# A change to a kernel

A Trainium2 kernel in raw Bass for eight cores. Each change is traced through the code before it is run; then its result is given, and at the end why.

## The inputs

From the reference program:

~~~python
D_MODEL = 1024
BATCH = 8
SEQ = 2048
DEPTH = 4
N_MIXERS = 2
N_A = (DEPTH + 1) // 2
N_B = DEPTH // 2
CONV_WIDTH = 31
POOL_WINDOWS = (2, 4, 8, 16)
N_POOL_GROUPS = len(POOL_WINDOWS)
POOL_GROUP = D_MODEL // N_POOL_GROUPS
D_FF = int(math.ceil(8 * D_MODEL / 3 / 256) * 256)
DN_ALPHA = float((2 * DEPTH) ** 0.25)
DN_BETA = float((8 * DEPTH) ** -0.25)
LN_EPS = 1e-5
kernel_name = "hybrid_conformer_conv_multiscale_pool_deepnorm"
def setup_inputs(seed: int = 0) -> dict:
    key = jax.random.key(seed)
    ks = jax.random.split(key, 24)
    f32 = jnp.float32
    D, C = D_MODEL, POOL_GROUP
    nrm = lambda k, shape, s: (jax.random.normal(k, shape, f32) * s).astype(f32)
    return {
        "x": nrm(ks[0], (BATCH, SEQ, D), 1.0),
        "a_w_in": nrm(ks[1], (N_A, D, 2 * D), D ** -0.5),
        "a_b_in": nrm(ks[2], (N_A, 2 * D), 0.01),
        "a_w_dw": nrm(ks[3], (N_A, CONV_WIDTH, 1, D), CONV_WIDTH ** -0.5),
        "a_b_dw": nrm(ks[4], (N_A, D), 0.01),
        "a_ln_g": 1.0 + nrm(ks[5], (N_A, D), 0.01),
        "a_ln_b": nrm(ks[6], (N_A, D), 0.01),
        "a_w_out": nrm(ks[7], (N_A, D, D), DN_BETA * D ** -0.5),
        "a_b_out": nrm(ks[8], (N_A, D), 0.01),
        "p_w": nrm(ks[9], (N_B, N_POOL_GROUPS, C, C), DN_BETA * C ** -0.5),
        "p_b": nrm(ks[10], (N_B, N_POOL_GROUPS, C), 0.01),
        "p_scale": 1.0 + nrm(ks[11], (N_B, D), 0.01),
        "ffn_w_gate": nrm(ks[12], (DEPTH, D, D_FF), D ** -0.5),
        "ffn_w_up": nrm(ks[13], (DEPTH, D, D_FF), D ** -0.5),
        "ffn_w_down": nrm(ks[14], (DEPTH, D_FF, D), DN_BETA * D_FF ** -0.5),
        "ln1_g": 1.0 + nrm(ks[15], (DEPTH, D), 0.01),
        "ln1_b": nrm(ks[16], (DEPTH, D), 0.01),
        "ln2_g": 1.0 + nrm(ks[17], (DEPTH, D), 0.01),
        "ln2_b": nrm(ks[18], (DEPTH, D), 0.01),
    }
~~~

## The kernel

This version passes the check below. Parts that the changes do not touch are left out, as marked.

~~~python
import contextlib
import numpy as np
import concourse.bass as bass
import concourse.mybir as mybir
from concourse.bass_utils import run_bass_kernel_spmd
F32 = mybir.dt.float32
BF16 = mybir.dt.bfloat16
AF = mybir.ActivationFunctionType
ALU = mybir.AluOpType
D = 1024
SEQ = 2048
NB = 8
DEPTH = 4
DFF = 2816
NJ = DFF // 128
HJ = NJ // 2
KW = 31
ALPHA = float((2 * DEPTH) ** 0.25)
EPS = 1e-5
NT = 512
NP = 2 * NT
# ... lines 22 to 28 stand in the diff
POOL_W = (2, 4, 8, 16)
SELF_WIN = 1000000000
class Sched:
    ENGS = ("pe", "act", "dve", "pool", "sp")
    DMA_LAT = 4.0
    DMA_RATE = 280.0e3
    SEM_LAT = 0.3
    TABLE = 1.28
    SLACK = {"pe": 0.25, "act": 0.1, "dve": 0.1, "pool": 0.0, "sp": 0.0}
    def __init__(self):
# ... lines 39 to 41 left out
        self.last_w = {}
        self.readers = {}
# ... lines 44 to 46 left out
        self.boost = 0.0
    def op(self, eng, fn, reads=(), writes=(), dma=None, dur=0.7, size=0, boost=0.0, table=None, lat=0.0):
        self.items.append((eng, fn, tuple(reads), tuple(writes), dma, dur, size, boost + self.boost, table, lat))
    def plan(self):
        n = len(self.items)
        preds = [set() for _ in range(n)]
        last_w, readers = {}, {}
        for i, it in enumerate(self.items):
# ... lines 55 to 74 left out
        for i in range(n - 1, -1, -1):
            it = self.items[i]
            tail = 0.0
            for s in succs[i]:
                same = self.items[s][0] == it[0] and it[4] is None
# ... lines 80 to 90 left out
        table = None
        order = []
        self.when = [0.0] * n
        while len(order) < n:
# ... lines 95 to 110 left out
            if it[8] is not None:
                if it[8] != table:
                    fin += self.TABLE
                table = it[8]
# ... lines 115 to 118 left out
            for s in succs[i]:
                same = self.items[s][0] == e and it[4] is None
                ready[s] = max(ready[s], fin + (0.0 if same else self.SEM_LAT))
# ... lines 122 to 124 left out
        self.order = order
        for i in order:
            self.commit(self.items[i])
    def commit(self, item):
        eng, fn, reads, writes, dma = item[:5]
        idx = len(self.ops[eng])
        deps = []
        for r in reads:
            if r in self.last_w:
                deps.append(self.last_w[r])
        for w in writes:
            if w in self.last_w:
                deps.append(self.last_w[w])
            deps.extend(self.readers.get(w, ()))
        need = {}
        for (sk, val, peng, pidx, pdma) in deps:
            if (not pdma) and peng == eng and dma is None:
                if pidx < idx - SELF_WIN or eng == "pe":
                    continue
            if self.seen[eng].get(sk, 0) >= val:
                continue
            if need.get(sk, 0) < val:
                need[sk] = val
        for sk, val in need.items():
            self.seen[eng][sk] = val
        if dma is None:
# ... lines 151 to 153 left out
        else:
            self.semkeys.add(dma)
            self.dcnt[dma] = self.dcnt.get(dma, 0) + 1
            tick = (dma, 16 * self.dcnt[dma], eng, idx, True)
            inc = (dma, 16)
# ... lines 159 to 165 left out
    def final_wait(self, eng, keys):
        need = {}
        for k in keys:
            t = self.last_w.get(k)
            cands = list(self.readers.get(k, ()))
            if t is not None:
                cands.append(t)
            for (sk, val, *_r) in cands:
                if need.get(sk, 0) < val:
                    need[sk] = val
        self.ops[eng].append((list(need.items()), None, None))
def _columns():
    at = {}
    n = 0
    def add(name, width):
        nonlocal n
        at[name] = n
        n += width
    add("g1", 8 * DEPTH)
# ... lines 185 to 199 stand in the diff
    at["raw"] = n
    for l in range(2):
        add(f"hb{l}", 16)
        add(f"sa{l}", 8)
    add("ag1", 8 * DEPTH)
    add("ab1", 8 * DEPTH)
    add("ag2", 8 * DEPTH)
    add("ab2", 8 * DEPTH)
    at["end"] = n
    return at
COL = _columns()
def build(layers):
    nc = bass.Bass("TRN2", target_bir_lowering=False)
    def dram(name, shape, kind="ExternalInput", dt=F32):
        return nc.dram_tensor(name, list(shape), dt, kind=kind).ap()
# ... lines 215 to 226 stand in the diff
        def sb(name, shape, dt=F32):
            return es.enter_context(nc.sbuf_tensor("sb_" + name, list(shape), dt))
        R = sb("R", [128, 8, SEQ])
        xT = sb("xT", [128, 2, 8, NP], BF16)
# ... lines 231 to 237 stand in the diff
        lnS = sb("lnS", [128, 2, NT])
        lnQ = sb("lnQ", [128, 2, NT])
        lnX = sb("lnX", [128, 2, NT])
        sgF = sb("sgF", [128, 2, NT])
# ... lines 242 to 247 stand in the diff
        Yb = Y[:].bitcast(BF16)
# ... lines 249 to 255 stand in the diff
            return cst[:, o:o + n]
        def RK(c, q, part=None):
            if q < 3:
                return [("R", c, q)]
            return [("R", c, q, p) for p in ((0, 1) if part is None else (part,))]
        def rq(c, q):
            return R[:, c, q * NT:(q + 1) * NT]
        PE_MM = 0.218
        DV = 0.72
        BOOST = 1000.0
        EVICT = 5000.0
# ... lines 267 to 274 stand in the diff
                                                  op0=ALU.mult),
                 reads=[("C0",)], writes=[("CD", name)], dur=0.2, boost=9 * BOOST)
        def consts():
            for l in range(2):
                derive(f"hb{l}", 16, f"bin{l}", 0.5)
                derive(f"sa{l}", 8, f"scale{l}", 1.0 / ALPHA)
            for k in ("1", "2"):
                derive("ag" + k, 8 * DEPTH, "g" + k, ALPHA)
                derive("ab" + k, 8 * DEPTH, "b" + k, ALPHA)
            S.op("dve", lambda e: e.tensor_tensor(out=col("ab2", 8, 8), in0=col("ab2", 8, 8),
                                                  in1=col("bout1", 0, 8), op=ALU.add),
                 reads=[("C0",), ("CD", "ab2")], writes=[("CD", "ab2")], dur=0.2, boost=8 * BOOST)
            for l in range(2):
                o = 16 * l
                S.op("dve", lambda e, l=l: e.tensor_tensor(out=fx[:, 0, 8 * l:8 * l + 8],
                                                           in0=col(f"scale{l}", 0, 8),
                                                           in1=col(f"pb{l}", 0, 8), op=ALU.mult),
                     reads=[("C0",)], writes=[("FX", 0)], dur=0.2, boost=8 * BOOST)
# ... lines 293 to 296 left out
        def flip(k, n=2):
            v = flips.get(k, 0)
            flips[k] = v + 1
            return v % n
        class Ring:
# ... lines 302 to 305 left out
            def load(self, after=()):
                if self.loaded >= len(self.seq):
                    return
                slot = self.loaded % self.depth
                ap, width = self.seq[self.loaded][1:]
                self.loaded += 1
                S.op("pool", lambda e: e.dma_start(out=self.buf[:, slot, 0:width], in_=ap), reads=after,
                     writes=[(self.name, slot)], dma=f"d_{self.name}{slot}", dur=0.6, size=128 * width * 4,
                     boost=EVICT if self.name == "WF" else 0.0)
            def get(self, tag):
                assert self.seq[self.asked][0] == tag, (self.seq[self.asked][0], tag)
                slot = self.asked % self.depth
                self.asked += 1
                return slot
        order = []
        for L in layers:
# ... lines 322 to 325 left out
        for pr, L in order:
# ... lines 327 to 335 left out
        for pr, L in order:
# ... lines 337 to 354 left out
        hT32 = hT[:].bitcast(F32)
        def sums(st):
            if st in (0, 1):
                return (lnS[:, st, :], lnQ[:, st, :], [("LS", st, 0), ("LS", st, 1)], [("LQ", st, 0), ("LQ", st, 1)])
            if st == 2:
                return (hT32[:, 8, :], hT32[:, 9, :], [("HT", 8, 0), ("HT", 8, 1)], [("HT", 9, 0), ("HT", 9, 1)])
            p = st[1]
            return (lnS[:, 1, p * NH:(p + 1) * NH], lnQ[:, 1, p * NH:(p + 1) * NH], [("LS", 1, p)], [("LQ", 1, p)])
        def width(st):
            return NH if isinstance(st, tuple) else NT
        def tt(n):
            return DV if n == NT else 0.42
        def ln_acc(st, c, z, zkeys, z_first=None):
            s_, q_, sk, qk = sums(st)
            n = width(st)
            if c == 0:
                S.op("act", lambda e: e.activation(out=q_, in_=z, func=AF.Square),
                     reads=zkeys, writes=qk, dur=0.65)
                return
            i = flip("lnX")
            S.op("act", lambda e: e.activation(out=lnX[:, i, 0:n], in_=z, func=AF.Square),
                 reads=zkeys, writes=[("LX", i)], dur=0.65)
            if c == 1:
                z0, k0 = z_first
                S.op("dve", lambda e: e.tensor_tensor(out=s_, in0=z0, in1=z, op=ALU.add),
                     reads=list(k0) + list(zkeys), writes=sk, dur=tt(n))
            else:
                S.op("dve", lambda e: e.tensor_tensor(out=s_, in0=s_, in1=z, op=ALU.add),
# ... lines 383 to 388 stand in the diff
            n = width(st)
            def mm(e):
                e.matmul(ps[:, bm, 0:n], onesm, s_, start=True, stop=True)
                return e.matmul(ps[:, bq, 0:n], onesm, q_, start=True, stop=True)
            S.op("pe", mm, reads=sk + qk + [("C0",)], writes=[("PS", bm), ("PS", bq)], dur=1.75 * n / NT)
            i = flip("lnX")
            S.op("act", lambda e: e.activation(out=lnX[:, i, 0:n], in_=ps[:, bm, 0:n], func=AF.Square),
                 reads=[("PS", bm)], writes=[("LX", i)], dur=0.65)
            S.op("act", lambda e: e.activation(out=s_, in_=ps[:, bm, 0:n], func=AF.Copy),
                 reads=[("PS", bm)], writes=sk, dur=0.65)
            S.op("dve", lambda e: e.tensor_tensor(out=q_, in0=ps[:, bq, 0:n], in1=lnX[:, i, 0:n], op=ALU.subtract),
                 reads=[("PS", bq), ("LX", i)], writes=qk, dur=tt(n))
            S.op("act", lambda e: e.activation(out=q_, in_=q_, func=AF.Ln, bias=EPS, scale=1.0),
                 reads=qk, writes=qk, dur=0.7, table="exp")
            S.op("act", lambda e: e.activation(out=q_, in_=q_, func=AF.Exp, scale=-0.5),
                 reads=qk, writes=qk, dur=0.7, table="exp", boost=2 * EVICT)
            for c in range(8):
                z, zk = tiles[c]
                S.op("dve", lambda e, z=z: e.tensor_tensor(out=z, in0=z, in1=s_, op=ALU.subtract),
                     reads=list(zk) + sk, writes=zk, dur=tt(n))
                S.op("dve", lambda e, z=z: e.tensor_tensor(out=z, in0=z, in1=q_, op=ALU.mult),
                     reads=list(zk) + qk, writes=zk, dur=tt(n))
                out(c)
# ... lines 412 to 421 left out
        def to_R(c, q, g, b, keys, part=None):
# ... lines 423 to 428 left out
            S.op("act", lambda e: e.activation(out=R[:, c, lo:hi], in_=R[:, c, lo:hi], func=AF.Identity, bias=b,
                                               scale=g),
                 reads=RK(c, q, part) + [("C0",)] + keys, writes=RK(c, q, part), dur=0.86 if part is None else 0.5)
        def ln1_out(q, L):
            def out(c):
                to_xT(c, q, col("g1", 8 * L + c), col("b1", 8 * L + c))
                to_R(c, q, col("ag1", 8 * L + c), col("ab1", 8 * L + c), [("CD", "ag1"), ("CD", "ab1")])
            return out
        def ln2_out(q, L, part=None):
            lo, hi = span(q, part)
            def out(c):
                if L == DEPTH - 1:
                    to_R(c, q, col("g2", 8 * L + c), col("b2", 8 * L + c), [], part)
                    if c % 2 == 1:
                        S.op("sp", lambda e: e.dma_start(
                            out=y_d[c - 1:c + 1, :, lo:hi].rearrange("c p t -> p c t"),
                            in_=R[:, c - 1:c + 1, lo:hi]),
                            reads=RK(c - 1, q, part) + RK(c, q, part), writes=[("Y_D", c, q, part)],
                            dma=f"d_y{q}_{part}_{c}", dur=0.7, size=(hi - lo) * 1024)
                    return
                if L % 2 == 1:
                    to_xT(c, q, col("g2", 8 * L + c), col("b2", 8 * L + c))
                to_R(c, q, col("ag2", 8 * L + c), col("ab2", 8 * L + c), [("CD", "ag2"), ("CD", "ab2")])
            return out
        def ln2(q, L, st, banks, part=None):
            tiles = r_tiles(q, part)
# ... lines 455 to 457 left out
        def ffn_stage(pr, L):
            def bank():
                return flip("fb", 4)
            def down(c, h, w, wk, part=None):
# ... lines 462 to 466 left out
                def mm(e):
                    ins = None
                    for jj in range(HJ):
                        ins = e.matmul(ps[:, b, 0:n], w[:, jj * 128:(jj + 1) * 128], hT[:, jj, at:at + n],
                                       start=(jj == 0), stop=(jj == HJ - 1))
                    return ins
# ... lines 473 to 477 left out
            def up(hf, jj, h, slot):
                bg, bu = bank(), bank()
                def mm(e, off, b):
                    ins = None
                    for k in range(8):
                        ins = e.matmul(ps[:, b, :], wF[:, slot, off + k * 128:off + (k + 1) * 128],
                                       xT[:, pr, k, h * NT:(h + 1) * NT], start=(k == 0), stop=(k == 7))
                    return ins
                xk = [("XT", pr, c, h) for c in range(8)]
                S.op("pe", lambda e: mm(e, 0, bg), reads=[("WF", slot)] + xk,
                     writes=[("PS", bg), ("FSEQ",)], dur=8 * PE_MM)
                S.op("pe", lambda e: mm(e, 1024, bu), reads=[("WF", slot)] + xk,
                     writes=[("PS", bu), ("FSEQ",)], dur=8 * PE_MM)
                i = flip("sgF")
                S.op("act", lambda e: e.activation(out=sgF[:, i, :], in_=ps[:, bg, :], func=AF.Silu),
                     reads=[("PS", bg)], writes=[("SG", i)], dur=0.65, table="silu", boost=EVICT)
                S.op("dve", lambda e: e.tensor_tensor(out=hT[:, jj, h * NT:(h + 1) * NT], in0=ps[:, bu, :],
                                                      in1=sgF[:, i, :], op=ALU.mult),
                     reads=[("PS", bu), ("SG", i)], writes=[("HT", jj, h)], dur=DV, boost=EVICT)
            for hf in range(2):
                if (pr, L) == LAST and hf == 1:
                    held = []
                    for c in range(8):
                        if c < 5:
                            lo = c * HJ * 128
                            w = xT[:, 0].rearrange("p k n -> p (k n)")[:, lo:lo + HJ * 128]
                            ks = [("XT", 0, k, h) for k in range(lo // NP, (lo + HJ * 128 - 1) // NP + 1)
                                  for h in range(2)]
# ... lines 506 to 512 stand in the diff
                    for h in range(2):
                        for jj in range(HJ):
                            up(hf, jj, h, ringF.get(("gu", pr, L, hf, jj)))
                            ringF.load()
                        for part in ((None,) if h == 0 else (0, 1)):
                            for c in range(8):
                                down(c, h, *held[c], part)
                    continue
                apart = (pr, L) == order[0] and hf == 0
                for hs in ((0,), (1,)) if apart else ((0, 1),):
                    for jj in range(HJ):
                        slot = ringF.get(("gu", pr, L, hf, jj))
                        for h in hs:
                            up(hf, jj, h, slot)
                        ringF.load()
                for c in range(8):
                    slot = ringF.get(("d", pr, L, hf, c))
                    for h in range(2):
                        down(c, h, wF[:, slot, 0:HJ * 128], [("WF", slot)])
# ... lines 532 to 540 stand in the diff
            bv, bg = bk["in"]
            def mm(e, off, b):
                ins = None
                for k in range(8):
                    ins = e.matmul(ps[:, b, :], wM[:, slot, off + k * 128:off + (k + 1) * 128],
                                   xT[:, pr, k, h * NT:(h + 1) * NT], start=(k == 0), stop=(k == 7))
                return ins
            xk = [("XT", pr, k, h) for k in range(8)]
            S.op("pe", lambda e: mm(e, 0, bv), reads=[("WM", slot)] + xk, writes=[("PS", bv)], dur=8 * PE_MM)
            S.op("pe", lambda e: mm(e, 1024, bg), reads=[("WM", slot)] + xk, writes=[("PS", bg)], dur=8 * PE_MM)
            S.op("act", lambda e: e.activation(out=vbt[:], in_=ps[:, bv, :], func=AF.Identity,
                                               bias=col(f"hb{l}", c), scale=0.5),
                 reads=[("PS", bv), ("CD", f"hb{l}")], writes=[("VB",)], dur=0.74)
            S.op("act", lambda e: e.activation(out=tgt[:], in_=ps[:, bg, :], func=AF.Tanh,
# ... lines 555 to 564 stand in the diff
            i = flip("x4", NX4)
            b = bk["cv"]
            y, yk = yt[0][c], yt[2][c]
            if L == 0 and q < 2:
                wt = wF[:, c // 2, (c % 2) * 1024:(c % 2 + 1) * 1024].rearrange("p (m k) -> p m k", k=32)
                wk = [("WF", c // 2)]
            else:
                iw = flip("w4")
                wt = w4[:, iw, :, :]
# ... lines 574 to 612 stand in the diff
                if c % 2 == 0:
                    slot = ringM.get(("out", q, L, c // 2))
                b = bk["o"][c % 2]
                def mm(e, b=b, slot=slot, c=c):
# ... lines 617 to 630 stand in the diff
        def pool_head(q, L):
            S.op("dve", lambda e: e.tensor_copy(out=xh[:, q % 2, :, :], in_=R[:, :, (q + 1) * NT - PP:(q + 1) * NT]),
                 reads=[k for c in range(8) for k in RK(c, q)], writes=[("XH", q % 2)], dur=0.25)
            W = NT + PP
            for g in range(4):
                w = POOL_W[g]
                i = g % 2
# ... lines 638 to 644 stand in the diff
                    S.op("dve", lambda e, t=t, cs=cs: e.tensor_copy(out=t[:, :, 0:PP], in_=xh[:, (q - 1) % 2, cs, :]),
                         reads=[("XH", (q - 1) % 2)], writes=pk, dur=0.2)
                S.op("act", lambda e, t=t, cs=cs: e.activation(
                    out=t[:, :, PP:W], in_=R[:, cs, q * NT:(q + 1) * NT], func=AF.Copy),
                    reads=rk + pk, writes=pk, dur=1.1)
                n = W
                sh = 1
                for _ in range(g + 1):
                    n -= sh
                    S.op("dve", lambda e, t=t, n=n, sh=sh: e.tensor_tensor(
                        out=t[:, :, 0:n], in0=t[:, :, 0:n], in1=t[:, :, sh:sh + n], op=ALU.add),
                        reads=pk, writes=pk, dur=1.28)
                    sh *= 2
                o = PP - (w - 1)
                yk = [("Y", 2 * g), ("Y", 2 * g + 1)]
                S.op("dve", lambda e, t=t, cs=cs, o=o, w=w: e.scalar_tensor_tensor(
                    out=Yb[:, cs, 0:NT], in0=t[:, :, o:o + NT], scalar=1.0 / w,
                    in1=R[:, cs, q * NT:(q + 1) * NT], op0=ALU.mult, op1=ALU.subtract),
# ... lines 663 to 671 left out
        def pool_out(q, L, st, banks):
            l = L // 2
            tiles = r_tiles(q)
            slot = ringM.get(("p", q, L))
            for c in range(8):
                b = 6 + c % 2
                g, m = divmod(c, 2)
                def mm(e, b=b, g=g, m=m):
                    ins = None
                    for kk in range(2):
                        o = ((g * 2 + m) * 2 + kk) * 128
                        ins = e.matmul(ps[:, b, :], wM[:, slot, o:o + 128], Yb[:, 2 * g + kk, 0:NT],
                                       start=(kk == 0), stop=(kk == 1))
                    return ins
# ... lines 686 to 695 left out
        def first_load(q, eng="sp", after=()):
            for cp in range(4):
                S.op(eng, lambda e, cp=cp: e.dma_start(
# ... lines 699 to 701 left out
                    boost=BOOST * (4 - q))
        def first_cast(q):
            pr, h = divmod(q, 2)
            for c in range(8):
# ... lines 706 to 708 left out
                S.op("dve", lambda e, c=c: e.tensor_scalar(out=rq(c, q), in0=rq(c, q), scalar1=ALPHA,
                                                           scalar2=col("bout0", c), op0=ALU.mult, op1=ALU.add),
                     reads=[*RK(c, q), ("C0",)], writes=[*RK(c, q)], dur=0.5)
        def mixer_stage(pr, L):
            q0, q1 = 2 * pr, 2 * pr + 1
            def ins(c, qs, first):
                slot = ringM.get(("in", L, c))
                for q in qs:
                    conv_in(q, L, c, slot, first if q == 0 else USUAL)
                ringM.load()
            if L == 0 and pr == 0:
                first_cast(q0)
                first_cast(q1)
                for c in range(8):
                    ins(c, (q0, q1), FREE)
                    if c in (3, 5):
                        q = 2 if c == 3 else 3
                        first_load(q, "pool", [("UD", L, c, q0)])
                        first_cast(q)
                    if c >= 2:
                        conv_taps(q0, L, c - 2, FREE, Y_HT)
                for c in (6, 7):
                    conv_taps(q0, L, c, FREE, Y_HT)
                conv_mid(q0, L, FREE, Y_HT)
                for c in range(8):
                    if c < EARLY_IN:
                        ins(c, (2, 3), USUAL)
                    conv_taps(q1, L, c, USUAL, Y_OWN)
                for _ in range(NWF):
                    ringF.load()
                conv_out(q0, L, FREE, Y_HT)
                for c in range(EARLY_IN, NEXT_IN):
                    ins(c, (2, 3), USUAL)
                conv_mid(q1, L, USUAL, Y_OWN)
                conv_out(q1, L, USUAL, Y_OWN)
                for c in range(NEXT_IN, 8):
                    ins(c, (2, 3), USUAL)
            elif L % 2 == 0:
                if L:
                    ln2(q0, L - 1, 0, (6, 7))
                    ln2(q1, L - 1, 1, (6, 7))
                    for c in range(8):
                        ins(c, (q0, q1), USUAL)
                for q in (q0, q1):
                    for c in range(8):
                        conv_taps(q, L, c, USUAL, Y_OWN)
                    conv_mid(q, L, USUAL, Y_OWN)
                    conv_out(q, L, USUAL, Y_OWN)
            else:
                ln2(q0, L - 1, 0, (4, 5))
                ln2(q1, L - 1, 1, (4, 5))
                pool_head(q0, L)
                pool_out(q0, L, 0, (4, 5))
                pool_head(q1, L)
                pool_out(q1, L, 1, (4, 5))
        for q in range(2):
            first_load(q)
        consts()
# ... lines 767 to 772 stand in the diff
            S.boost = 0.0
            ffn_stage(pr, L)
        S.boost = MIX
        ln2(0, DEPTH - 1, 0, (4, 5))
        ln2(1, DEPTH - 1, 1, (4, 5))
        ln2(2, DEPTH - 1, 0, (6, 7))
        ln2(3, DEPTH - 1, (1, 0), (4, 5), 0)
        ln2(3, DEPTH - 1, (1, 1), (6, 7), 1)
        S.plan()
        S.final_wait("sp", [("Y_D", c, q, p) for q in range(4) for c in (1, 3, 5, 7)
                            for p in ((None,) if q < 3 else (0, 1))])
        sems = {k: es.enter_context(nc.semaphore(f"s_{k}")) for k in sorted(S.semkeys)}
# ... lines 785 to 789 left out
            def matmul(self, *a, **k):
                r = self.e.matmul(*a, **k)
                if self.first is None:
                    self.first = r
                return r
        def run(name, e):
            for waits, fn, inc in S.ops[name]:
                waits = list(waits)
# ... lines 798 to 800 left out
                for sk, val in waits:
                    e.wait_ge(sems[sk], val)
                if fn is not None:
                    if name == "pe":
                        px = FirstIns(e)
                        ins = fn(px)
                        first = px.first
                    else:
                        ins = fn(e)
# ... lines 810 to 812 left out
                    ins.then_inc(sems[inc[0]], inc[1])
        @block.tensor
        def _(e):
            run("pe", e)
        @block.scalar
        def _(e):
            run("act", e)
        @block.vector
        def _(e):
            run("dve", e)
        @block.gpsimd
        def _(e):
            run("pool", e)
        @block.sync
        def _(e):
            run("sp", e)
    return nc
def _cols8(v):
    return np.asarray(v, np.float32).reshape(-1, 128).T
def _prep(inputs, layers):
# ... lines 833 to 859 stand in the diff
        wu = f(inputs["ffn_w_up"][L]).reshape(8, 128, NJ, 128).transpose(2, 1, 0, 3).reshape(NJ, 128, 1024)
        m[f"wgu{L}"] = np.ascontiguousarray(np.concatenate([wg, wu], axis=2))
        wd = f(inputs["ffn_w_down"][L]).reshape(2, HJ, 128, 8, 128).transpose(0, 3, 2, 1, 4)
        m[f"wd{L}"] = np.ascontiguousarray(wd).reshape(16, 128, HJ * 128)
# ... lines 864 to 870 stand in the diff
            m[f"wp{L}"] = np.ascontiguousarray(wp).reshape(128, 2048)
    return m
_CACHE = {}
def _get_nc(layers):
    key = tuple(layers)
    if key not in _CACHE:
        _CACHE[key] = build(list(layers))
    return _CACHE[key]
def _run(inputs, x, layers):
    common = _prep(inputs, layers)
    nc = _get_nc(layers)
    in_maps = []
    for b in range(NB):
        mm = dict(common)
        mm["x"] = np.ascontiguousarray(x[b].T).reshape(8, 128, SEQ)
        in_maps.append(mm)
    res = run_bass_kernel_spmd(nc, in_maps, core_ids=list(range(NB)))
    ys = [np.asarray(r["y"], dtype=np.float32).reshape(D, SEQ).T for r in res.results]
    return np.ascontiguousarray(np.stack(ys, axis=0))
# ... lines 890 to 892 left out
~~~

## The check

Each version is built for the chip and then run in the instruction-level simulator with its race detector on. The run must end, and the outputs must be finite and agree with the reference within bounds. A version can fail by a data race, a semaphore race, a deadlock, NaN or inf, wrong values, a read of memory that it has not written, or a refusal by the build. The simulator fills memory that was never written with NaN and refuses most reads of bytes that still belong to an earlier tile.

## Change 1, to the kernel above

~~~diff
--- before.py
+++ after.py
@@ -22,7 +22,7 @@
 NH = NT // 2
 UP = 32
 PP = 16
-XW = NT + 28
+XW = NH + 12
 NWF = 4
 NWM = 3
 NX4 = 3
@@ -185,15 +185,15 @@
     add("b1", 8 * DEPTH)
     add("g2", 8 * DEPTH)
     add("b2", 8 * DEPTH)
-    add("sel", 32)
+    add("sel", 16)
     add("ones", 128)
+    add("same", 128)
     add("invc", 16)
     for l in range(2):
         add(f"bin{l}", 16)
-        add(f"lag{l}", 256)
-        add(f"bdw{l}", 8)
-        add(f"lng{l}", 8)
-        add(f"lnb{l}", 8)
+        add(f"bdw{l}", 16)
+        add(f"lng{l}", 16)
+        add(f"lnb{l}", 16)
         add(f"bout{l}", 8)
         add(f"scale{l}", 8)
         add(f"pb{l}", 8)
@@ -215,12 +215,13 @@
     x_d = dram("x", [8, 128, SEQ])
     y_d = dram("y", [8, 128, SEQ], kind="ExternalOutput")
     cst_d = dram("cst", [128, COL["raw"]])
+    lag_d = dram("lag", [2, 128, 512])
     wgu_d = {L: dram(f"wgu{L}", [NJ, 128, 2048]) for L in layers}
     wd_d = {L: dram(f"wd{L}", [16, 128, HJ * 128]) for L in layers}
     win_d = {L: dram(f"win{L}", [8, 128, 2048]) for L in (0, 2)}
     wout_d = {L: dram(f"wout{L}", [4, 128, 2048]) for L in (0, 2)}
     wp_d = {L: dram(f"wp{L}", [128, 2048]) for L in (1, 3)}
-    ud = {L: dram(f"ud{L}", [8, 128, SEQ], kind="Internal", dt=BF16) for L in (0, 2)}
+    ud = {L: dram(f"ud{L}", [2, 8, 128, SEQ // 2], kind="Internal", dt=BF16) for L in (0, 2)}
     S = Sched()
     es = contextlib.ExitStack()
     with es:
@@ -231,7 +232,7 @@
         hT = sb("hT", [128, HJ, NP], BF16)
         wF = sb("wF", [128, NWF, 2048], BF16)
         wM = sb("wM", [128, NWM, 2048], BF16)
-        x4 = sb("x4", [128, NX4, 4, XW], BF16)
+        x4 = sb("x4", [128, NX4, 8, XW], BF16)
         w4 = sb("w4", [128, 2, 32, 32], BF16)
         ust = sb("ust", [128, 3, NT], BF16)
         Y = sb("Y", [128, 8, NT])
@@ -242,6 +243,7 @@
         vbt = sb("vbt", [128, NT])
         tgt = sb("tgt", [128, NT])
         cst = sb("cst", [128, COL["end"]])
+        lag = sb("lag", [128, 2, 512], BF16)
         xh = sb("xh", [128, 2, 8, PP])
         fx = sb("fx", [128, 2, 16])
         ps = es.enter_context(nc.psum_tensor("ps", [128, 8, NT], F32))
@@ -249,7 +251,8 @@
         pw = x4[:, 0:2].rearrange("p i g w -> p (i g w)").bitcast(F32).rearrange(
             "p (i c w) -> p i c w", i=2, c=2)
         onesm = cst[:, COL["ones"]:COL["ones"] + 128]
-        sel32 = cst[:, COL["sel"]:COL["sel"] + 32]
+        samem = cst[:, COL["same"]:COL["same"] + 128]
+        sel16 = cst[:, COL["sel"]:COL["sel"] + 16]
         invc = cst[:, COL["invc"]:COL["invc"] + 16]
         def col(name, i=0, n=1):
             o = COL[name] + i
@@ -267,8 +270,11 @@
         MIX = 200.0
         EARLY_IN = 5
         NEXT_IN = 7
+        def load_lags(l, after):
+            S.op("pool", lambda e: e.dma_start(out=lag[:, l, :], in_=lag_d[l]), reads=after, writes=[("LAG", l)],
+                 dma=f"d_lag{l}", dur=0.6, size=262144)
         S.op("sp", lambda e: e.dma_start(out=cst[:, 0:COL["raw"]], in_=cst_d), writes=[("C0",)],
-             dma="d_cst", size=480000, dur=0.6, boost=3.5 * BOOST)
+             dma="d_cst", size=128 * 4 * COL["raw"], dur=0.6, boost=3.5 * BOOST)
         def derive(name, n, src, mul, plus=None):
             dst = col(name, 0, n)
             S.op("dve", lambda e: e.tensor_scalar(out=dst, in0=col(src, 0, n), scalar1=mul, scalar2=None,
@@ -383,6 +389,39 @@
                      reads=sk + list(zkeys), writes=sk, dur=tt(n))
             S.op("dve", lambda e: e.tensor_tensor(out=q_, in0=q_, in1=lnX[:, i, 0:n], op=ALU.add),
                  reads=qk + [("LX", i)], writes=qk, dur=tt(n))
+        def phase_finish(st, tiles, banks, out):
+            bm, bq = banks
+            s_, q_, sk, qk = sums(st)
+            for t, k in ((s_, sk), (q_, qk)):
+                S.op("dve", lambda e, t=t: e.tensor_tensor(out=t[:, 0:NH], in0=t[:, 0:NH], in1=t[:, NH:NT],
+                                                           op=ALU.add), reads=k, writes=k, dur=tt(NH))
+            s_, q_ = s_[:, 0:NH], q_[:, 0:NH]
+            def mm(e):
+                e.matmul(ps[:, bm, 0:NH], samem, s_, start=True, stop=True)
+                return e.matmul(ps[:, bq, 0:NH], samem, q_, start=True, stop=True)
+            S.op("pe", mm, reads=sk + qk + [("C0",)], writes=[("PS", bm), ("PS", bq)], dur=0.9)
+            i = flip("lnX")
+            S.op("act", lambda e: e.activation(out=lnX[:, i, 0:NH], in_=ps[:, bm, 0:NH], func=AF.Square),
+                 reads=[("PS", bm)], writes=[("LX", i)], dur=0.45)
+            S.op("act", lambda e: e.activation(out=s_, in_=ps[:, bm, 0:NH], func=AF.Copy),
+                 reads=[("PS", bm)], writes=sk, dur=0.45)
+            S.op("dve", lambda e: e.tensor_tensor(out=q_, in0=ps[:, bq, 0:NH], in1=lnX[:, i, 0:NH],
+                                                  op=ALU.subtract),
+                 reads=[("PS", bq), ("LX", i)], writes=qk, dur=tt(NH))
+            S.op("act", lambda e: e.activation(out=q_, in_=q_, func=AF.Ln, bias=EPS, scale=1.0),
+                 reads=qk, writes=qk, dur=0.45, table="exp")
+            S.op("act", lambda e: e.activation(out=q_, in_=q_, func=AF.Exp, scale=-0.5),
+                 reads=qk, writes=qk, dur=0.45, table="exp", boost=2 * EVICT)
+            sw = s_.unsqueeze(1).to_broadcast([128, 2, NH])
+            qw = q_.unsqueeze(1).to_broadcast([128, 2, NH])
+            for c in range(8):
+                z, zk = tiles[c]
+                zw = z.rearrange("p (b n) -> p b n", b=2)
+                S.op("dve", lambda e, zw=zw: e.tensor_tensor(out=zw, in0=zw, in1=sw, op=ALU.subtract),
+                     reads=list(zk) + sk, writes=zk, dur=DV)
+                S.op("dve", lambda e, zw=zw: e.tensor_tensor(out=zw, in0=zw, in1=qw, op=ALU.mult),
+                     reads=list(zk) + qk, writes=zk, dur=DV)
+                out(c)
         def ln_finish(st, tiles, banks, out):
             bm, bq = banks
             s_, q_, sk, qk = sums(st)
@@ -506,7 +545,7 @@
                         else:
                             k = 2 * (c - 5)
                             w = Yb[:, k:k + 2, :].rearrange("p k n -> p (k n)")[:, 0:HJ * 128]
-                            ks = [("Y", k), ("Y", k + 1)]
+                            ks = [("Y", k), ("YD", k), ("Y", k + 1), ("YD", k + 1)]
                         S.op("pool", lambda e, w=w, c=c: e.dma_start(out=w, in_=wd_d[L][hf * 8 + c]),
                              writes=ks, dma=f"d_held{c}", dur=0.6, size=128 * HJ * 128 * 4)
                         held.append((w, ks))
@@ -532,9 +571,10 @@
                     ringF.load()
         USUAL = {"in": (4, 5), "cv": 6, "o": (6, 7), "ln": (6, 7), "st": 0, "st1": 1}
         FREE = {"in": (0, 1), "cv": 2, "o": (2, 3), "ln": (2, 3), "st": 2, "st1": 2}
-        Y_OWN = ([Y[:, c, :] for c in range(8)], [Yb[:, c, 0:NT] for c in range(8)], [[("Y", c)] for c in range(8)])
-        Y_HT = ([hT32[:, c, :] for c in range(8)], [hT[:, c, 0:NT] for c in range(8)],
-                [[("HT", c, 0), ("HT", c, 1)] for c in range(8)])
+        Y_OWN = ([Y[:, c, :] for c in range(8)], [Yb[:, c, :] for c in range(8)],
+                 [[("Y", c), ("YD", c)] for c in range(8)], "d_yo")
+        Y_HT = ([hT32[:, c, :] for c in range(8)], [hT[:, c, :] for c in range(8)],
+                [[("HT", c, 0), ("HT", c, 1)] for c in range(8)], "d_yh")
         def conv_in(q, L, c, slot, bk):
             l = L // 2
             pr, h = divmod(q, 2)
@@ -555,10 +595,14 @@
                                                bias=col(f"hb{l}", 8 + c), scale=0.5),
                  reads=[("PS", bg), ("CD", f"hb{l}")], writes=[("TG",)], dur=0.74, table="silu")
             i = flip("ust", 3)
-            S.op("dve", lambda e: e.scalar_tensor_tensor(out=ust[:, i, :], in0=tgt[:], scalar=1.0, in1=vbt[:],
-                                                         op0=ALU.add, op1=ALU.mult),
+            S.op("dve", lambda e: e.scalar_tensor_tensor(
+                out=ust[:, i, :].rearrange("p (f n) -> p n f", f=2),
+                in0=tgt[:].rearrange("p (n f) -> p n f", f=2), scalar=1.0,
+                in1=vbt[:].rearrange("p (n f) -> p n f", f=2), op0=ALU.add, op1=ALU.mult),
                  reads=[("TG",), ("VB",)], writes=[("US", i)], dur=DV)
-            S.op("sp", lambda e: e.dma_start(out=ud[L][c, :, q * NT:(q + 1) * NT], in_=ust[:, i, :]),
+            S.op("sp", lambda e: e.dma_start(
+                out=ud[L][:, c, :, q * NH:(q + 1) * NH].rearrange("f p n -> p f n"),
+                in_=ust[:, i, :].rearrange("p (f n) -> p f n", f=2)),
                  reads=[("US", i)], writes=[("UD", L, c, q)], dma=f"d_us{i}", dur=0.45, size=131072, lat=1.0)
         def conv_taps(q, L, c, bk, yt):
             l = L // 2
@@ -574,39 +618,53 @@
                 wk = [("W4", iw)]
             if not (L == 0 and q == 1):
                 S.op("dve", lambda e: e.tensor_tensor(
-                    out=wt, in0=sel32.unsqueeze(1).to_broadcast([128, 32, 32]),
-                    in1=col(f"lag{l}", 32 * c, 32).unsqueeze(2).to_broadcast([128, 32, 32]), op=ALU.mult),
-                    reads=[("C0",)], writes=wk, dur=1.25)
+                    out=wt.rearrange("p m (k f) -> p m k f", f=2),
+                    in0=sel16.unsqueeze(1).unsqueeze(3).to_broadcast([128, 32, 16, 2]),
+                    in1=lag[:, l, 64 * c:64 * c + 64].rearrange("p (m f) -> p m f", f=2).unsqueeze(2).to_broadcast(
+                        [128, 32, 16, 2]), op=ALU.mult),
+                    reads=[("C0",), ("LAG", l)], writes=wk, dur=1.25)
             if q == 0:
-                S.op("dve", lambda e: e.memset(x4[:, i, :, 0:32], 0.0), writes=[("X4", i, s) for s in range(4)],
+                S.op("dve", lambda e: e.memset(x4[:, i, :, 0:16], 0.0), writes=[("X4", i, s) for s in range(8)],
                      dur=0.15)
-            for s in range(4):
-                o = q * NT - 28 - s
+            for s in range(8):
+                f, o = s // 4, q * NH - 12 - s % 4
                 z = max(0, -o)
-                src = ud[L][c, :, o + z:o + XW].rearrange("(g p) w -> p g w", g=4)
-                S.op("sp", lambda e, s=s, z=z, src=src: e.dma_start(out=x4[s * 32:(s + 1) * 32, i, :, z:XW],
+                src = ud[L][f, c, :, o + z:o + XW].rearrange("(g p) w -> p g w", g=8)
+                S.op("sp", lambda e, s=s, z=z, src=src: e.dma_start(out=x4[s * 16:(s + 1) * 16, i, :, z:XW],
                                                                     in_=src),
                      reads=[("UD", L, c, q)] + ([("UD", L, c, q - 1)] if q else []), writes=[("X4", i, s)],
-                     dma=f"d_x4_{i}_{s}", dur=0.55, size=138240, lat=3.0)
+                     dma=f"d_x4_{i}", dur=0.55, size=68608, lat=3.0)
             def mm(e):
                 ins = None
-                for m in range(8):
-                    for g in range(4):
-                        ins = e.matmul(ps[g * 32:(g + 1) * 32, b, :], wt[:, m * 4 + g, :],
-                                       x4[:, i, g, 28 - 4 * m:28 - 4 * m + NT], start=(m == 0), stop=(m == 7))
+                for h in range(2):
+                    for m in range(4):
+                        for g in range(4):
+                            ins = e.matmul(ps[g * 32:(g + 1) * 32, b, h * NH:(h + 1) * NH], wt[:, m * 8 + 2 * g + h, :],
+                                           x4[:, i, 2 * g + h, 12 - 4 * m:12 - 4 * m + NH],
+                                           start=(m == 0), stop=(m == 3))
                 return ins
-            S.op("pe", mm, reads=[("X4", i, s) for s in range(4)] + wk, writes=[("PS", b)], dur=1.9)
-            S.op("act", lambda e: e.activation(out=y, in_=ps[:, b, :], func=AF.Identity,
-                                               bias=col(f"bdw{l}", c), scale=1.0),
-                 reads=[("PS", b), ("C0",)], writes=yk, dur=0.74)
+            S.op("pe", mm, reads=[("X4", i, s) for s in range(8)] + wk, writes=[("PS", b)], dur=1.1)
+            for h in range(2):
+                S.op("act", lambda e, h=h: e.activation(out=y[:, h * NH:(h + 1) * NH], in_=ps[:, b, h * NH:(h + 1) * NH],
+                                                        func=AF.Identity, bias=col(f"bdw{l}", 2 * c + h), scale=1.0),
+                     reads=[("PS", b), ("C0",)], writes=yk[h:h + 1], dur=0.48)
             ln_acc(bk["st"], c, y, yk, (yt[0][0], yt[2][0]))
         def conv_mid(q, L, bk, yt):
             l = L // 2
             def out(c):
-                S.op("act", lambda e: e.activation(out=yt[1][c], in_=yt[0][c], func=AF.Silu,
-                                                   bias=col(f"lnb{l}", c), scale=col(f"lng{l}", c)),
-                     reads=yt[2][c] + [("C0",)], writes=yt[2][c], dur=0.86, table="silu")
-            ln_finish(bk["st"], [(yt[0][c], yt[2][c]) for c in range(8)], bk["ln"], out)
+                y, yb, (tk, dk) = yt[0][c], yt[1][c], yt[2][c]
+                for h in range(2):
+                    S.op("act", lambda e, h=h: e.activation(
+                        out=yb[:, h * NH:(h + 1) * NH], in_=y[:, h * NH:(h + 1) * NH], func=AF.Silu,
+                        bias=col(f"lnb{l}", 2 * c + h), scale=col(f"lng{l}", 2 * c + h)),
+                        reads=[tk, ("C0",)] if h == 0 else [tk, dk, ("C0",)], writes=[tk], dur=0.5, table="silu")
+                step = yb.ap[0][0]
+                for f in range(2):
+                    src = bass.AP(yb.tensor, yb.offset + f * step, [[2 * step, 64], [NH, 2], [1, NH]])
+                    S.op("sp", lambda e, f=f, src=src: e.dma_start(
+                        out=yb[:, NT + f * NH:NT + (f + 1) * NH], in_=src),
+                        reads=[tk], writes=[dk], dma=f"{yt[3]}{c}_{f}", dur=0.55, size=65536)
+            phase_finish(bk["st"], [(yt[0][c], yt[2][c]) for c in range(8)], bk["ln"], out)
         def conv_out(q, L, bk, yt):
             tiles = r_tiles(q)
             for c in range(8):
@@ -617,14 +675,15 @@
                     ins = None
                     for k in range(8):
                         o = (c % 2) * 1024 + k * 128
-                        ins = e.matmul(ps[:, b, :], wM[:, slot, o:o + 128], yt[1][k], start=(k == 0), stop=(k == 7))
+                        ins = e.matmul(ps[:, b, :], wM[:, slot, o:o + 128], yt[1][k][:, NT:NP], start=(k == 0), stop=(k == 7))
                     return ins
-                S.op("pe", mm, reads=[("WM", slot)] + [k for ks in yt[2] for k in ks], writes=[("PS", b)],
+                S.op("pe", mm, reads=[("WM", slot)] + [ks[1] for ks in yt[2]], writes=[("PS", b)],
                      dur=8 * PE_MM)
                 if c % 2 == 1:
                     ringM.load()
-                S.op("dve", lambda e, b=b, c=c: e.tensor_tensor(out=rq(c, q), in0=rq(c, q), in1=ps[:, b, :],
-                                                                op=ALU.add),
+                rv = rq(c, q).rearrange("p (n f) -> p n f", f=2)
+                S.op("dve", lambda e, b=b, rv=rv: e.tensor_tensor(
+                    out=rv, in0=rv, in1=ps[:, b, :].rearrange("p (f n) -> p n f", f=2), op=ALU.add),
                      reads=[("PS", b), *RK(c, q)], writes=[*RK(c, q)], dur=DV)
                 ln_acc(bk["st1"], c, tiles[c][0], tiles[c][1], tiles[0])
             ln_finish(bk["st1"], tiles, bk["ln"], ln1_out(q, L))
@@ -638,7 +697,7 @@
                 t = pw[:, i, :, :]
                 cs = slice(2 * g, 2 * g + 2)
                 rk = [*RK(2 * g, q), *RK(2 * g + 1, q)]
-                pk = [("X4", i, s) for s in range(4)]
+                pk = [("X4", i, s) for s in range(8)]
                 if q == 0:
                     S.op("dve", lambda e, t=t: e.memset(t[:, :, 0:PP], 0.0), writes=pk, dur=0.2)
                 else:
@@ -767,6 +826,8 @@
         ringM.load()
         ringM.load([("R", 4, 0), ("R", 6, 0)])
         ringM.load([("R", 2, 1)])
+        load_lags(0, [("R", 6, 0)])
+        load_lags(1, [("UD", 0, 7, 1)])
         for pr, L in order:
             S.boost = MIX
             mixer_stage(pr, L)
@@ -833,27 +894,40 @@
     f = lambda a: np.ascontiguousarray(np.asarray(a, dtype=np.float32))
     m = {}
     cst = np.zeros((128, COL["raw"]), np.float32)
+    lags = np.zeros((2, 128, 512), np.float32)
     def put(name, v):
         cst[:, COL[name]:COL[name] + v.shape[1]] = v
     put("g1", _cols8(f(inputs["ln1_g"]).reshape(-1)))
     put("b1", _cols8(f(inputs["ln1_b"]).reshape(-1)))
     put("g2", _cols8(f(inputs["ln2_g"]).reshape(-1)))
     put("b2", _cols8(f(inputs["ln2_b"]).reshape(-1)))
-    put("sel", np.tile(np.eye(32, dtype=np.float32), (4, 1)))
+    put("sel", np.tile(np.eye(16, dtype=np.float32), (8, 1)))
     put("ones", np.full((128, 128), 1.0 / D, np.float32))
+    put("same", np.tile(np.eye(2, dtype=np.float32) / D, (64, 64)))
     put("invc", np.tile(1.0 / np.arange(1, 17, dtype=np.float32), (128, 1)))
     for l in range(2):
         put(f"bin{l}", _cols8(inputs["a_b_in"][l]))
-        lag = np.zeros((32, D), np.float32)
-        lag[0:KW] = f(inputs["a_w_dw"][l])[::-1, 0, :]
-        put(f"lag{l}", lag.reshape(8, 4, 8, 4, 32).transpose(1, 4, 2, 0, 3).reshape(128, 256))
-        put(f"bdw{l}", _cols8(inputs["a_b_dw"][l]))
-        put(f"lng{l}", _cols8(inputs["a_ln_g"][l]))
-        put(f"lnb{l}", _cols8(inputs["a_ln_b"][l]))
+        taps = np.zeros((33, D), np.float32)
+        taps[1:KW + 1] = f(inputs["a_w_dw"][l])[::-1, 0, :]
+        lag = np.zeros((2, 4, 16, 8, 4, 8, 2), np.float32)
+        for par in range(2):
+            for s in range(4):
+                for j in range(4):
+                    for ph in range(2):
+                        k = ph - par + 2 * (4 * j + s)
+                        lag[par, s, :, :, j, :, ph] = taps[k + 1].reshape(8, 8, 16).transpose(2, 0, 1)
+        lags[l] = lag.reshape(128, 512)
+        def halves(v):
+            v = np.asarray(v, np.float32).reshape(8, 4, 2, 16).transpose(1, 3, 0, 2)
+            return np.repeat(v.reshape(64, 16), 2, axis=0)
+        put(f"bdw{l}", halves(inputs["a_b_dw"][l]))
+        put(f"lng{l}", halves(inputs["a_ln_g"][l]))
+        put(f"lnb{l}", halves(inputs["a_ln_b"][l]))
         put(f"bout{l}", _cols8(inputs["a_b_out"][l]))
         put(f"scale{l}", _cols8(inputs["p_scale"][l]))
         put(f"pb{l}", _cols8(f(inputs["p_b"][l]).reshape(-1)))
     m["cst"] = cst
+    m["lag"] = lags
     for L in layers:
         l = L // 2
         wg = f(inputs["ffn_w_gate"][L]).reshape(8, 128, NJ, 128).transpose(2, 1, 0, 3).reshape(NJ, 128, 1024)
@@ -864,7 +938,7 @@
         if L % 2 == 0:
             win = f(inputs["a_w_in"][l]).reshape(8, 128, 2, 8, 128).transpose(3, 1, 2, 0, 4)
             m[f"win{L}"] = np.ascontiguousarray(win).reshape(8, 128, 2048)
-            wo = f(inputs["a_w_out"][l]).reshape(8, 128, 4, 2, 128).transpose(2, 1, 3, 0, 4)
+            wo = f(inputs["a_w_out"][l]).reshape(8, 4, 2, 16, D).transpose(0, 1, 3, 2, 4).reshape(8, 128, 4, 2, 128).transpose(2, 1, 3, 0, 4)
             m[f"wout{L}"] = np.ascontiguousarray(wo).reshape(4, 128, 2048)
         else:
             wp = f(inputs["p_w"][l]).reshape(4, 2, 128, 2, 128).transpose(2, 0, 3, 1, 4)
~~~

### Trace

1. The diff, in order.
   - `XW` 540 to 268; `sel` 16 columns; new `same`; per-half `bdw`, `lng`, `lnb`; lag columns leave `cst`.
   - `lag_d` added; `ud` split by time parity; `x4` becomes `[128, 3, 8, 268]`; `lag` tile added.
   - `samem`, `sel16`, `load_lags` and `phase_finish` added.
   - Held loads name `("YD", k)`; `Y_OWN` and `Y_HT` gain 1024-wide views and DMA names.
   - `conv_in` de-interleaves; `conv_taps` issues eight loads per slot on one semaphore, `d_x4_{i}`, instead of one semaphore per `s`.
   - Matmuls run per half; `conv_mid` adds SBUF-to-SBUF DMAs; `conv_out` reads `[NT:NP]` and re-interleaves.
   - `pool_head` keys, two lag loads and the host preparation change.

2. Space in bytes: R 65536, xT 32768, hT 22528, wF 16384, wM 12288, x4 12864, w4 4096, ust 3072, Y 16384, lnS/lnQ/lnX/sgF 16384, vbt/tgt 4096, cst 768*4 = 3072, lag 2048, xh 1024, fx 128. The total is 212672. The Trainium skill's SBUF page leaves about 208 KiB, or about 212,800, so only a hundred-odd bytes remain.

3. Do the taps land correctly? `x4[s*16.., w]` holds parity f = s//4 at index q*256-12-s%4+w. The matmul reads w = 12-4m+n, so the lag is ph-par+2(4m+s%4), exactly the host's `k`. It spans -1 to 31; `taps` has 33 rows with zero at both ends. The last read ends at 12+256 = 268. At q=0, z is at most 15 and the memset covers 0:16. Values close.

4. PSUM: four matmuls accumulate half h=0 in every quadrant, then h=1 issues `start=True` into the same bank. The skill's PSUM page says this clears bits and leaves data. h=0 is already complete, so its sums survive.

5. Channel order: the output partition is 32g+2k+ph with half h. The DMA source `[[2*step, 64], [NH, 2], [1, NH]]` starts at partition f, and row (a,h) goes to destination partition 2a+h. Later dimensions move only inside the row. `wo` orders rows (g,k,h), and `halves` yields partition 2(16g+k)+ph, column 2c+h. `samem` joins equal parity, after the two halves are added. `rv` pairs (n f) with (f n). These agree. The source is 64x2x256 and the destination 128x256, equal in element count; whether the builder demands equal shapes is not printed.

6. In-place Silu: h=0 reads bytes 0-1023 and writes 0-511; h=1 reads 1024-2047 and writes 512-1023. The copies then write 1024-2047. h=1 reads `dk`, so the copies wait for it. Could PE miss f=0 by waiting only for f=1? Copy f=1 writes `dk` too and waits for f=0 before issue, so the order is transitive. The next tile's h=0 write waits for both DMAs through `tk`, and the h=1 write waits for PE through `dk`.

7. Lag: `load_lags(0, ...)` writes `("LAG", 0)` before `wt` is built. `load_lags(1, [("UD", 0, 7, 1)])` is recorded before anyone writes that UD key, so it gets no delay; the later UD store waits for it instead. This edge runs forward in program order and makes no cycle. The gpsimd cast from fp32 to bf16 is allowed. `pw` slot i spans 8*268/2 = 1072 words, 536 per c, and 528 are used.

8. Now `dma=f"d_x4_{i}"`. In `commit`, each DMA gets the tick `16 * self.dcnt[dma]`. For slot 2 the first use is q=0, c=2: ticks 16 to 128. The second use, q=0, c=5, has a memset that writes all eight keys; DVE waits for the maximum, 128, which is a complete count. Its loads then get ticks 144, 160, ..., 256. PE reads all eight keys and waits for 256, again complete.

9. The next use of slot 2 is q=1, c=0, as eight q=0 flips used 0,1,2,0,1,2,0,1. No memset happens here. Load s=0 writes `("X4", 2, 0)`, whose `last_w` is the s=0 load of c=5, tick 144. SP's `seen` need not hold it: the loads of c=5 waited on DVE for this slot, not on `d_x4_2`. `need` therefore gets `d_x4_2 >= 144`.

10. Who can meet 144? After 128, eight DMAs issued without waits on each other each add 16. Any of them, or a mix of partial engine increments, can carry the count to 144. The skill's DMA page says completion is not FIFO per issuing engine, and warns that two in-flight DMAs on one semaphore fill each other's counts. The wait meant for s=0 can be met by s=5.

11. Does the PE dependency close this? `deps` takes `last_w` before `readers`, so the printed order puts `d_x4_2 >= 144` ahead of the PE wait. The PE tick, which implies 256, protects the bytes: no data overwrite follows. It does not order the earlier semaphore wait after the other seven increments. Lines 798-800, which might move one wait, are left out, as are 159-165; the printed `seen` update records only direct waits and has no transitive closure that would drop 144. The old `d_x4_{i}_{s}` had one DMA per semaphore between waits, so its wait had one possible source.

12. The pattern recurs for s=1 at 160 and so on, and for q=2 and q=3. The other new names, `d_lag{l}`, `d_yh{c}_{f}` and `d_yo{c}_{f}`, are each used by one DMA at a time, and the count of semaphores stays far below 256.

13. Weighing: arithmetic, space and data order close. The intermediate wait on a semaphore shared by eight concurrent loads remains, and it is present in every schedule. The forecast is a semaphore race at the first refill of an `x4` slot without a memset. The doubt is whether the detector accepts the wait because the PE wait beside it covers the data.

Verdict before the run: it fails with a semaphore race (chance of passing: 34 in 100).

### Result

The version failed with a semaphore race.

~~~text
SemaphoreRace: SP (I-19380) waits for semaphore $138 s_d_x4_0 >= 272, which can be met by SP (I-19351) (incremented it to 272) and also by SP (I-19358) (incremented it to 384): on hardware the wait may pass after either.
~~~

## Trying a fix

Steps 8 to 11 found this. On slot 0 the q=0, c=6 loads tick 272 to 384; q=1, c=1 loads `s=0`, so SP waits for 272, which the load reaching 384 can also meet. An unconditional memset makes DVE wait for 384 before any refill.

~~~diff
--- before.py
+++ after.py
@@ -624,7 +624,6 @@
                         [128, 32, 16, 2]), op=ALU.mult),
                     reads=[("C0",), ("LAG", l)], writes=wk, dur=1.25)
-            if q == 0:
-                S.op("dve", lambda e: e.memset(x4[:, i, :, 0:16], 0.0), writes=[("X4", i, s) for s in range(8)],
-                     dur=0.15)
+            S.op("dve", lambda e: e.memset(x4[:, i, :, 0:16], 0.0), writes=[("X4", i, s) for s in range(8)],
+                 dur=0.15)
             for s in range(8):
                 f, o = s // 4, q * NH - 12 - s % 4
~~~

Every refill now follows a memset naming all eight keys. DVE waits for the group's complete count, and SP then waits only for DVE, so no partial count remains. At q > 0 the loads overwrite columns 0:16. No bytes or semaphores are added, and the edges run forward. The schedule shifts slightly, and a race or wrong value hidden behind this message may still appear. Chance of passing: 84 in 100.

The patched version passed the check.

The pass confirms that a full-count wait before each `x4` refill in `conv_taps` clears the race; nothing was run on a chip. The patch adds more order than needed: PE already protected the bytes, yet refills at q > 0 now queue behind DVE, giving up their direct start after PE. The forecast's "SP then waits only for DVE" is false: `reads=[("UD", L, c, q)]` still brings waits for the `d_us` stores.

## Why change 1 failed

Among DMAs that each add 16, a wait for at least a count is safe against an uncounted increment only when that increment is ordered after the wait, or after the increments that the wait counted, or when the waiting engine has already passed a wait or an explicit drain that implies that count. Here none of these held; the Trainium skill's DMA page gives the same warning for DMAs sharing a semaphore.

In the kernel before the change, `dma=f"d_x4_{i}_{s}"` gave each such wait one DMA per fill. By the printed code, only the checker objects: SP also waits for PE, or had already seen its tick, so no bytes are overwritten early. This takes the left-out lines 159-165 to record PE as a reader and lines 798-800 to keep its wait. Not run on a chip.

The trace in hindsight. Steps 9 to 11 decided it: the refill's writer wait falls inside a group of eight increments, while the PE wait protects the data. Step 9 worked slot 2 and the message shows slot 0, by the same mechanism; whether slot 2's own wait was also open, as step 13's "first refill" supposes, the message does not show. Step 12 says that the pattern recurs for s=1 at 160. The tracker derives that wait, but on SP it stands behind the s=0 load's PE wait, which implies the full 256, so unlike the first load's wait it cannot pass early; whether the detector would report it was not shown. The result settles step 13's doubt: the detector does not excuse the wait because PE covers the bytes. The patched version's pass supports steps 2 to 7 in the simulator, including the copy shapes doubted in step 5 and the placement of `load_lags(1, ...)` in step 7. Step 11 left the unseen wait handling open, and step 12's "far below 256" rested partly on left-out lines. Step 13's "every schedule" was not run.

To carry over. When several concurrent DMAs are merged onto one semaphore, list every wait that the tracker derives from each single DMA. A value short of the group's full count is ambiguous unless every increment that it leaves out is ordered after the wait or after the increments that it counts, or the waiting engine has already passed a wait or an explicit drain that implies that value; a wait that only follows it protects the data but does not settle which DMA met it.
